# A change to a kernel

A Trainium2 kernel in raw Bass. Each change is traced through the code before it is run; then its result is given, and at the end why.

## The inputs

From the reference program:

~~~python
D_MODEL = 1024
BATCH = 1
SEQ = 128
DEPTH = 2
DEC_BATCH = 1
DEC_SEQ = 128
PAST_LEN = 128
GRID_W = 64
N_MIXERS = 2
N_ATTN_LAYERS = (DEPTH + N_MIXERS - 1) // N_MIXERS
N_CONV_LAYERS = DEPTH // N_MIXERS
N_HEADS = 8
HEAD_DIM = 64
V_DIM = 2 * HEAD_DIM
ROPE_THETA = 10000.0
Q_BLOCK = 128
CONV_WIDTH = 31
N_EXPERTS = 16
N_GROUPS = 4
EXPERTS_PER_GROUP = N_EXPERTS // N_GROUPS
TOP_K = 2
D_EXPERT = 512
EPS = 1e-6
kernel_name = 'hybrid_diffattn_conformer_moe_prefix_dit_step'
_drawn_inputs = setup_inputs
def setup_inputs(seed: int = 0) -> dict:
    key = jax.random.key(seed)
    ks = list(jax.random.split(key, 40))
    def nrm(i, shape, scale):
        return jax.random.normal(ks[i], shape, jnp.float32) * scale
    D = D_MODEL
    return {
        'x_prompt': nrm(0, (BATCH, SEQ, D), 1.0),
        'x_sample': nrm(1, (DEC_BATCH, DEC_SEQ, D), 1.0),
        'cache_k': nrm(2, (DEC_BATCH, N_ATTN_LAYERS, PAST_LEN, N_HEADS, 2 * HEAD_DIM), 1.0),
        'cache_v': nrm(3, (DEC_BATCH, N_ATTN_LAYERS, PAST_LEN, N_HEADS, V_DIM), 1.0),
        'c': nrm(4, (DEC_BATCH, D), 1.0),
        'c_ctx': nrm(5, (D,), 1.0),
        'norm1_g': 1.0 + nrm(6, (DEPTH, D), 0.02),
        'norm2_g': 1.0 + nrm(7, (DEPTH, D), 0.02),
        'ada_w': nrm(8, (DEPTH, D, 6 * D), 0.5 * D ** -0.5),
        'ada_b': nrm(9, (DEPTH, 6 * D), 0.01),
        'attn_w_qkv': nrm(10, (N_ATTN_LAYERS, D, 3 * D), D ** -0.5),
        'attn_w_o': nrm(11, (N_ATTN_LAYERS, D, D), D ** -0.5),
        'attn_lambda_q1': nrm(12, (N_ATTN_LAYERS, HEAD_DIM), 0.1),
        'attn_lambda_k1': nrm(13, (N_ATTN_LAYERS, HEAD_DIM), 0.1),
        'attn_lambda_q2': nrm(14, (N_ATTN_LAYERS, HEAD_DIM), 0.1),
        'attn_lambda_k2': nrm(15, (N_ATTN_LAYERS, HEAD_DIM), 0.1),
        'attn_subln_g': 1.0 + nrm(16, (N_ATTN_LAYERS, V_DIM), 0.02),
        'conv_w_pw1': nrm(17, (N_CONV_LAYERS, D, 2 * D), D ** -0.5),
        'conv_b_pw1': nrm(18, (N_CONV_LAYERS, 2 * D), 0.01),
        'conv_w_dw': nrm(19, (N_CONV_LAYERS, CONV_WIDTH, D), CONV_WIDTH ** -0.5),
        'conv_b_dw': nrm(20, (N_CONV_LAYERS, D), 0.01),
        'conv_ln_g': 1.0 + nrm(21, (N_CONV_LAYERS, D), 0.02),
        'conv_ln_b': nrm(22, (N_CONV_LAYERS, D), 0.01),
        'conv_w_pw2': nrm(23, (N_CONV_LAYERS, D, D), D ** -0.5),
        'conv_b_pw2': nrm(24, (N_CONV_LAYERS, D), 0.01),
        'router_w': nrm(25, (D, N_EXPERTS), D ** -0.5),
        'router_bias': nrm(26, (N_EXPERTS,), 0.01),
        'moe_w_gate': nrm(27, (DEPTH, N_EXPERTS, D, D_EXPERT), D ** -0.5),
        'moe_w_up': nrm(28, (DEPTH, N_EXPERTS, D, D_EXPERT), D ** -0.5),
        'moe_w_down': nrm(29, (DEPTH, N_EXPERTS, D_EXPERT, D), D_EXPERT ** -0.5),
        'final_norm_g': 1.0 + nrm(30, (D,), 0.02),
    }
def setup_inputs(seed=0):
    import zlib
    import numpy as np
    out = dict(_drawn_inputs(seed))
    spreads = {}
    factors = {'norm1_g': 2.8,
     'attn_lambda_q2': 8.396,
     'attn_subln_g': 3.379,
     'conv_b_pw1': 18.183,
     'conv_b_dw': 11.588,
     'conv_ln_g': 10.573,
     'conv_ln_b': 30.456,
     'conv_b_pw2': 8.0,
     'final_norm_g': 7.506,
     'cache_k': 8.0,
     'cache_v': 8.0}
    for name, (base, spread) in spreads.items():
        noise = np.random.default_rng([zlib.crc32(name.encode()), seed]).standard_normal(out[name].shape)
        drawn = base * np.exp(spread * noise) if base else spread * noise
        out[name] = jnp.asarray(drawn.astype(out[name].dtype))
    for name, factor in factors.items():
        out[name] = (out[name] * factor).astype(out[name].dtype)
    return out
~~~

## The kernel

This version passes the check below. Parts that the changes do not touch are left out, as marked.

~~~python
from contextlib import ExitStack
import numpy as np
import concourse.bass as bass
from concourse import mybir
F32 = mybir.dt.float32
F32R = mybir.dt.float32r
I32 = mybir.dt.int32
ALU = mybir.AluOpType
ACT = mybir.ActivationFunctionType
AX = mybir.AxisListType.X
P = 128
D = 1024
DC = D // P
T = 128
HT = T // 2
NH = 8
HD = 64
NE = 16
NG = 4
FE = 512
FC = FE // P
# ... lines 22 to 24 left out
LAMBDA_INIT = 0.2
# ... lines 26 to 32 left out
ADA_BLOCKS = 12
QKV_BLOCKS = 12
WO_BLOCKS = 4
# ... lines 36 to 41 left out
BASE_PROJ = [BASE_ADA1[k] + ADA_BLOCKS for k in range(2)]
BASE_ADA2 = [BASE_PROJ[0] + QKV_BLOCKS, BASE_PROJ[1] + PW1_BLOCKS]
BASE_OUT = [BASE_ADA2[k] + ADA_BLOCKS for k in range(2)]
BASE_MOE = [BASE_OUT[0] + WO_BLOCKS, BASE_OUT[1] + PW2_BLOCKS]
# ... lines 46 to 59 left out
V_BPW1, V_BDW, V_LNG, V_LNB, V_SUB, V_ALL = 0, 16, 24, 32, 40, 41
# ... lines 61 to 81 left out
def expert_place(e, what):
    kind, half = "GDU".index(what[0]), int(what[1])
    if e == 0:
        return (0, None, 2)[kind] + half
    return 6 * e - 2 + (half if e == NE else 2 * kind + half)
NATIVE = "U1"
NOT_SPLIT = {BASE_MOE[k] + expert_place(e, NATIVE) for k in range(2) for e in range(NE)}
for k in range(2):
    NOT_SPLIT |= set(range((BASE_ADA2[0], BASE_PROJ[1])[k], BASE_MOE[k]))
SPLIT = [n for n in range(BASE_MOE[1] + MOE_BLOCKS) if n not in NOT_SPLIT]
SPLITS = 10
HI_SLOT = {n: 3 + (n - BASE_PROJ[0]) % 2 if BASE_PROJ[0] <= n < BASE_ADA2[0]
           else sum(n0 <= b < n for b in SPLIT) % HI
           for n0, n1 in zip([0] + BASE_PROJ[:1] + BASE_MOE[:1] + BASE_ADA1[1:] + BASE_MOE[1:],
                             BASE_PROJ[:1] + BASE_MOE[:1] + BASE_ADA1[1:] + BASE_MOE[1:] + [BASE_MOE[1] + MOE_BLOCKS])
           for n in SPLIT if n0 <= n < n1}
def split_index(n):
# ... lines 99 to 105 stand in the diff
    with ctx:
        base = 16512
        place = [base]
# ... lines 109 to 120 left out
        x = sb("x", [P, 2, D])
# ... lines 122 to 147 left out
        cache_v_sb = at("cache_v_sb", moe_at, [P, D])
# ... lines 149 to 151 left out
        cache_k_sb = at("cache_k_sb", split_at + 40960, [P, D])
# ... lines 153 to 179 left out
        chan = sb("chan", [P, V_ALL])
        wdw = sb("wdw", [P, DC, KW])
        cond = sb("cond", [P, 2, DC])
        silu_c = sb("silu_c", [P, 2, DC])
        lam_in = at("lam_in", mod_at + 20480, [P, 4, HD])
        lam = sb("lam", [P, 8])
# ... lines 186 to 196 left out
        bank = [ctx.enter_context(nc.psum_tensor(f"bank{i}", [P, 512], F32)) for i in range(8)]
        ACC, G, U, DN, X = bank[0:4], bank[4], bank[5], bank[6], bank[7]
        def sem(name):
            return ctx.enter_context(nc.semaphore(name))
# ... lines 201 to 206 stand in the diff
        act_chain, dve_chain = sem("act_chain"), sem("dve_chain")
        cond_silu, condT_ready = sem("cond_silu"), sem("condT_ready")
        ada_mm, part_evac, ada_evac = sem("ada_mm"), sem("part_evac"), sem("ada_evac")
        ada_gmm, ada_gcopy = sem("ada_gmm"), sem("ada_gcopy")
        ada2_evac, scale2_done = sem("ada2_evac"), sem("scale2_done")
        condM_ready = sem("condM_ready")
        chan_mm, chan_ready = sem("chan_mm"), sem("chan_ready")
        lam_sums, lam_exp = sem("lam_sums"), sem("lam_exp")
        ssq, ms_ready, rms_ready, h_ready = sem("ssq"), sem("ms_ready"), sem("rms_ready"), sem("h_ready")
        hT_low = sem("hT_low")
        hT_mm, hT_act, hT_dve = sem("hT_mm"), sem("hT_act"), sem("hT_dve")
        x_mix, x_add, x_moe = sem("x_mix"), sem("x_add"), sem("x_moe")
        qkv_c, qkv_l, roped = sem("qkv_c"), sem("qkv_l"), sem("roped")
        qk_mm, qkT_act, qkT_dve = sem("qk_mm"), sem("qkT_act"), sem("qkT_dve")
        scores_mm, max_done, exp_done = sem("scores_mm"), sem("max_done"), sem("exp_done")
        combined, pT_mm, pT_evac = sem("combined"), sem("pT_mm"), sem("pT_evac")
        pv_mm, o_evac, o_normed, oT_mm, oT_evac = (sem("pv_mm"), sem("o_evac"), sem("o_normed"),
                                                   sem("oT_mm"), sem("oT_evac"))
        sub_ms, sub_rms = sem("sub_ms"), sem("sub_rms")
        wdw_mm, wdw_ready, sig_done, u_done = sem("wdw_mm"), sem("wdw_ready"), sem("sig_done"), sem("u_done")
        pads_zero, conv_dve = sem("pads_zero"), sem("conv_dve")
        sum_mm, centred, squared, var_mm = sem("sum_mm"), sem("centred"), sem("squared"), sem("var_mm")
        var_ready, std_ready, scaled, conv_silu = (sem("var_ready"), sem("std_ready"), sem("scaled"),
                                                   sem("conv_silu"))
        logits_mm, scores_ready, assigned, pos_mm, routed = (
            sem("logits_mm"), sem("scores_ready"), sem("assigned"), sem("pos_mm"), sem("routed"))
        p2_built, gathered, xs_hi, xs_lo = sem("p2_built"), sem("gathered"), sem("xs_hi"), sem("xs_lo")
        g_low, g_folded = sem("g_low"), sem("g_folded")
        u_low, u_folded, silu_done = sem("u_low"), sem("u_folded"), sem("silu_done")
        sel_mm, sel_evac, act_done, actT_mm = sem("sel_mm"), sem("sel_evac"), sem("act_done"), sem("actT_mm")
        as_hi, as_lo = sem("as_hi"), sem("as_lo")
        yh_done, yl_done, scat = sem("yh_done"), sem("yl_done"), sem("scat")
        over = [{n: sem(f"over{k}_{n}") for n in ("w", "pe", "act", "dve")} for k in range(2)]
        fin_mm = sem("fin_mm")
# ... lines 241 to 244 left out
        def high(sc, n, i=None):
            wait_block(sc, n, i)
            before = [b for b in SPLIT if b < n and HI_SLOT[b] == HI_SLOT[n]]
            if before:
                sc.wait_ge(pe_used, lin(i, RING, before[-1] + 1))
            sc.activation(w_hi[:, HI_SLOT[n], :, :], ring[:, n % RING, :, :], ACT.Copy).then_inc(hi_done, 1)
        def low(ve, n, i=None):
            k = split_index(n)
            ve.wait_ge(hi_done, lin(i, SPLITS, k + 1))
            ve.tensor_tensor(w_lo[n % RING][:, :, :], ring[:, n % RING, :, :], w_hi[:, HI_SLOT[n], :, :],
                             ALU.subtract).then_inc(lo_done, 1)
        def lin(i, per_i, const):
            return const if i is None else i * per_i + const
        def ada_block(layer, n):
            src = a["ada_w"][layer].rearrange("(p c) n -> p c n", c=DC)
            g, hf = n // 2, n % 2
            return src[:, 4 * hf:4 * hf + 4, g * 512:(g + 1) * 512]
        def qkv_block(n):
            src = a["attn_w_qkv"][0].rearrange("(p c) n -> p c n", c=DC)
            g, hf = n // 2, n % 2
            return src[:, 4 * hf:4 * hf + 4, g * 512:(g + 1) * 512]
        def wo_block(n):
            src = a["attn_w_o"][0].rearrange("(c p) n -> p c n", p=P)
# ... lines 268 to 270 left out
        def pw1_block(n):
            src = a["conv_w_pw1"][0].rearrange("(p c) n -> p c n", c=DC)
            g, hf = PW1_ORDER[n // 2], n % 2
            return src[:, 4 * hf:4 * hf + 4, g * 512:(g + 1) * 512]
        def pw2_block(n):
            src = a["conv_w_pw2"][0].rearrange("(c p) n -> p c n", p=P)
            g, hf = n // 2, n % 2
            return src[:, 4 * hf:4 * hf + 4, g * 512:(g + 1) * 512]
        def expert_block(layer, e, what):
            half = int(what[1])
            if what[0] == "D":
                src = a["moe_w_down"][layer, e].rearrange("(p c) n -> p c n", c=FC)
                return src[:, :, 512 * half:512 * half + 512]
            src = a["moe_w_gate" if what[0] == "G" else "moe_w_up"][layer, e].rearrange("(p c) f -> p c f", c=DC)
            return src[:, 4 * half:4 * half + 4, :]
        def mixed(dram, t, g):
            return dram[t * HT:(t + 1) * HT, :]
        xp, xl = a["x_prompt"][0], a["x_sample"][0]
        def transposed(tens, q, t):
            return tens[:, 4 * q:4 * q + 4, :, t * HT:(t + 1) * HT]
        def evac_transposed(copy, ni, t, q):
            src = bank[2 * t + q][:, :]
            if ni % 2:
                return copy(hTm[:, 4 * q:4 * q + 4, t, :], src.rearrange("p (c i) -> p c i", c=4))
            return copy(transposed(hT if ni else hT_hi, q, t), src.rearrange("p (c g i) -> p c g i", c=4, g=2))
        def ada2_bank(layer, n):
            return bank[ADA2_BANKS[layer][n % len(ADA2_BANKS[layer])]]
        def qk_target(m):
# ... lines 299 to 308 stand in the diff
            (rows[32:34, :], a["final_norm_g"].rearrange("(r n) -> r n", n=512)),
            (rows[34:36, :], a["conv_b_pw2"][0].rearrange("(r n) -> r n", n=512)),
        ]
        SMALL = [
# ... lines 313 to 319 left out
            (lam_in[:, 0, :], a["attn_lambda_q1"][0].partition_broadcast(P)),
            (lam_in[:, 1, :], a["attn_lambda_k1"][0].partition_broadcast(P)),
# ... lines 322 to 327 stand in the diff
            def load(n, src, i=None):
                sp.dma_start(ring[:, n % RING, :, :], src).then_inc(landed[n % RING], 16)
            def free(n, i=None):
                if n >= 0:
                    sp.wait_ge(pe_used, lin(i, RING, n + 1))
            def moe_stream(layer):
                def expert_step(e0, i=None):
                    e = lin(i, 2, e0)
                    for what in ("G0", "G1", "D0", "D1", "U0", "U1"):
                        if (what[0] == "D" and e0 == 0) or (what[0] != "D" and e0 == NE):
                            continue
                        n = BASE_MOE[layer] + expert_place(e0, what)
                        free(n - RING, i)
                        load(n, expert_block(layer, e - 1 if what[0] == "D" else e, what))
                expert_step(0)
                expert_step(1)
                with sp.Fori(0, 6) as i:
# ... lines 345 to 348 left out
            def overflow(layer):
                sp.wait_ge(routed, 3 * layer + 3)
                n_over = sp.value_load(flag[0:1, 0:1], min_val=0, max_val=1)
                with sp.If(n_over > 0):
                    o = over[layer]
                    for r in range(OVER):
                        with sp.Fori(0, NE) as e:
# ... lines 356 to 363 stand in the diff
                    free(BASE_ADA1[layer] + n - RING)
                    load(BASE_ADA1[layer] + n, ada_block(layer, n))
                for n in range(n_proj):
                    free(BASE_PROJ[layer] + n - RING)
                    load(BASE_PROJ[layer] + n, proj(n))
# ... lines 369 to 376 left out
            sp.wait_ge(h_ready, 10)
            for t in range(2):
                sp.dma_start(mixed(y_prompt[0], t, 0), h[0:HT, t, :]).then_inc(out_y, 16)
                sp.dma_start(mixed(y_sample[0], t, 1), h[HT:P, t, :]).then_inc(out_y, 16)
            sp.wait_ge(out_y, 64)
            sp.wait_ge(out_kv, 32)
        @block.tensor
        def _(pe):
# ... lines 385 to 387 left out
            def adaln(layer):
# ... lines 389 to 402 left out
                        mm.then_inc(pe_used, 1)
                def fold(n):
# ... lines 405 to 410 stand in the diff
                    if n in (2, 3):
                        row_bcast(bank[4 + n][:, :], R_G1[layer] + n - 2, True).then_inc(ada_gmm, 1)
# ... lines 413 to 437 left out
            def transpose_h(ni):
                for t in range(2):
                    pe.wait_ge(h_ready, 2 * ni + t + 1)
# ... lines 441 to 445 left out
                        mm.then_inc(hT_mm, 1)
                pe.wait_ge(hT_act, 2 * ni + 2)
# ... lines 448 to 453 stand in the diff
                    for hf in range(2):
                        b = BASE_PROJ[0] + 2 * n + hf
# ... lines 456 to 466 left out
            def qk_transposes():
                pe.wait_ge(qkv_c, 6)
                pe.wait_ge(in_cache_k, 16)
                for m, (what, g, q) in enumerate(QK_ITEMS):
# ... lines 471 to 474 left out
                    for k in range(4):
                        hd = 4 * q + k
                        src = (cache_k_sb[:, hd * P:(hd + 1) * P] if what == 2
# ... lines 478 to 483 left out
                pe.wait_ge(in_cache_v, 16)
# ... lines 485 to 550 left out
            def convolution():
# ... lines 552 to 556 left out
                b0 = BASE_PROJ[1]
# ... lines 558 to 583 left out
                pe.wait_ge(conv_silu, DC)
# ... lines 585 to 610 left out
            def experts(layer):
                eo, b0 = NE * layer, BASE_MOE[layer]
# ... lines 613 to 704 left out
            def overflow(layer):
                o = over[layer]
                n_over = pe.value_load(flag[0:1, 0:1], min_val=0, max_val=1)
                with pe.If(n_over > 0):
                    for r in range(OVER):
                        with pe.Fori(0, NE) as e:
# ... lines 711 to 736 left out
                            for hf, out in enumerate((DN, X)):
# ... lines 738 to 747 left out
            pe.wait_ge(in_first, IN_FIRST)
            for layer in range(2):
                adaln(layer)
                pe.wait_ge(ada_evac, 6 * layer + 6)
                pe.wait_ge(ada_gcopy, 2 * layer + 2)
# ... lines 753 to 759 stand in the diff
                else:
                    convolution()
                pe.wait_ge(x_mix, 4 * layer + 4)
# ... lines 763 to 772 left out
        def _(sc):
            def square_sums(ni):
                for t in range(2):
                    sc.activation(h[:, t, :], x[:, t, :], ACT.Square,
                                  accum_out=stat[:, t:t + 1]).then_inc(ssq, 1)
                sc.wait_ge(ms_ready, ni + 1)
                sc.activation(stat[:, 4:6], stat[:, 2:4], ACT.Sqrt).then_inc(rms_ready, 1)
            def evac_hT(ni):
                for q in range(2):
                    sc.wait_ge(hT_mm, 4 * ni + q + 1)
                    evac_transposed(lambda o, i_: sc.activation(o, i_, ACT.Copy), ni, 0, q).then_inc(hT_act, 1)
            def adaln(layer):
# ... lines 785 to 796 left out
                for n in range(8):
                    if n < 6:
                        high(sc, BASE_ADA1[layer] + 2 * n)
                        high(sc, BASE_ADA1[layer] + 2 * n + 1)
                    if 1 <= n < 7:
# ... lines 802 to 807 stand in the diff
                              .broadcast_to([P, DC, 2, HT]), ACT.Copy).then_inc(condM_ready, 1)
            def ada2_copy(layer, n):
                sc.wait_ge(pe_used, BASE_ADA2[layer] + 2 * n + 2)
                sc.activation(mod[:, 3 + n // 2, (n % 2) * 512:(n % 2) * 512 + 512],
# ... lines 812 to 818 stand in the diff
                        continue
                    n -= 1
                    sc.wait_ge(pe_used, BASE_PROJ[0] + 2 * n + 2)
# ... lines 822 to 825 left out
                sc.dma_start(new_k, qkv[:, 0, D:2 * D]).then_inc(out_kv, 16)
                sc.dma_start(new_v, qkv[:, 0, 2 * D:3 * D]).then_inc(out_kv, 16)
# ... lines 828 to 866 left out
                for m in range(4):
                    g, q = m // 2, m % 2
                    sc.wait_ge(oT_mm, m + 1)
# ... lines 870 to 875 stand in the diff
                    sc.wait_ge(pe_used, BASE_PROJ[1] + 4 * q + 4)
                    if cc >= 2:
                        sc.wait_ge(u_done, cc - 1)
                    sc.activation(sig[:, cc % 2, :], bank[4 * q + 2 + k // 2][:, (k % 2) * 256:(k % 2) * 256 + 256],
                                  ACT.Sigmoid, bias=chan[:, V_BPW1 + DC + cc:V_BPW1 + DC + cc + 1])\
# ... lines 881 to 889 left out
                for c in range(DC):
                    sc.activation(conv_act[:, c, :, :, :].rearrange("p t g i -> p g t i"),
# ... lines 892 to 897 stand in the diff
                    par = e0 % 2
                    sc.wait_ge(gathered, lin(i, 2, eo + e0 + 1))
                    if eo + e0 >= 2:
                        sc.wait_ge(pe_used, lin(i, RING, b0 + (expert_place(e0 - 2, "U1") + 1 if e0 >= 2 else 0)))
                    sc.activation(xs[:, par, :, 0:SLOTS], X[:, :].rearrange("p (c s) -> p c s", c=DC),
                                  ACT.Copy).then_inc(xs_hi, 1)
                def expert_step(e0, i=None):
                    ahead = blocks_ahead(e0)
                    def split():
                        n = next(ahead)
                        if n is not None:
                            high(sc, b0 + n, i)
                    if e0:
                        sc.wait_ge(pe_used, lin(i, RING, b0 + expert_place(e0 - 1, "U1") + 1))
# ... lines 912 to 915 left out
                    if e0 < NE:
                        sc.wait_ge(pe_used, lin(i, RING, b0 + expert_place(e0, "G1") + 1))
# ... lines 918 to 920 left out
                    if e0:
                        sc.wait_ge(actT_mm, lin(i, 2, eo + e0))
                        if eo + e0 >= 2:
                            sc.wait_ge(pe_used, lin(i, RING, b0 + (expert_place(e0 - 1, "D1") + 1 if e0 >= 2 else 0)))
# ... lines 925 to 941 left out
                    if e0 < NE:
# ... lines 943 to 947 left out
                        sc.activation(selT[:, e0 % 2, :, :], X[:, 0:2 * P], ACT.Copy).then_inc(sel_evac, 1)
                        sc.activation(gate_slot[:, :], X[:, 2 * P:2 * P + 1], ACT.Copy).then_inc(sel_evac, 1)
                    split()
                def high_result(e0, hf, i=None):
                    sc.wait_ge(pe_used, lin(i, RING, b0 + expert_place(e0, f"D{hf}") + 1))
# ... lines 953 to 961 stand in the diff
                with sc.Fori(0, 6) as i:
                    expert_step(2, i)
# ... lines 964 to 966 left out
            def overflow(layer):
                o = over[layer]
                n_over = sc.value_load(flag[0:1, 0:1], min_val=0, max_val=1)
                with sc.If(n_over > 0):
                    for r in range(OVER):
# ... lines 972 to 997 stand in the diff
                    convolution()
                sc.wait_ge(x_mix, 4 * layer + 4)
                square_sums(2 * layer + 1)
                evac_hT(2 * layer + 1)
# ... lines 1002 to 1005 left out
                overflow(layer)
            sc.wait_ge(x_moe, 2)
# ... lines 1008 to 1013 stand in the diff
        @block.vector
        def _(ve):
            chain = [0]
            def link(ins):
                chain[0] += 1
                ins.then_inc(dve_chain, 1)
                ve.wait_ge(dve_chain, chain[0])
            def adaln(layer):
# ... lines 1022 to 1025 left out
                for g in range(2):
# ... lines 1027 to 1029 left out
                    ve.tensor_tensor(condT[:, :, 2 * g + 1, :], c32, condT[:, :, 2 * g, :],
                                     ALU.subtract).then_inc(condT_ready, 1)
                def finish(n):
                    ve.wait_ge(ada_mm, 6 * layer + n + 1)
                    dst = mod[:, n // 2, (n % 2) * 512:(n % 2) * 512 + 512]
                    src = bank[2 + n % 4][:, :]
                    if n in (2, 3):
                        ve.wait_ge(ada_gcopy, 2 * layer + n - 1)
                        ins = ve.scalar_tensor_tensor(out=dst, in0=src, scalar=1.0, in1=dst,
                                                      op0=ALU.add, op1=ALU.mult)
                    else:
                        ins = ve.tensor_copy(dst, src)
                    ins.then_inc(ada_evac, 1)
                for n in range(8):
                    if n < 6:
                        low(ve, BASE_ADA1[layer] + 2 * n)
# ... lines 1046 to 1051 stand in the diff
                    cols = slice(q * 512, (q + 1) * 512)
                    ve.scalar_tensor_tensor(out=mod[:, 4, cols], in0=mod[:, 4, cols], scalar=1.0,
                                            in1=bank[2 + q][:, :], op0=ALU.add, op1=ALU.mult)\
                      .then_inc(scale2_done, 1)
            def rms(ni):
                ve.wait_ge(ssq, 2 * ni + 2)
# ... lines 1058 to 1066 stand in the diff
                    ve.wait_ge(ada_evac, 6 * layer + 4)
                for t in range(2):
# ... lines 1069 to 1074 stand in the diff
            def add_gated(layer, gate):
                for n in range(2):
                    ve.wait_ge(pe_used, BASE_MOE[layer] - 2 + 2 * n)
                    for t in range(2):
                        cols = slice(n * 512, (n + 1) * 512)
# ... lines 1080 to 1088 stand in the diff
                        for q in range(2):
                            for t in range(2):
                                ve.wait_ge(hT_mm, 4)
                                ve.wait_ge((hT_act, hT_dve)[t], q + 1)
# ... lines 1093 to 1098 stand in the diff
                    ve.tensor_copy(qkv[:, 1, n * 512:(n + 1) * 512], bank[5 + 2 * (n % 2)][:, :]).then_inc(qkv_l, 1)
                ve.wait_ge(qkv_l, 6)
                qk = qkv[:, 1, 0:2 * D].rearrange("p (n a two f) -> p n a two f", n=32, a=2, two=2)
# ... lines 1102 to 1105 left out
                ve.tensor_tensor(s1, x1, sin, ALU.mult)
                link(ve.tensor_tensor(s2, x2, sin, ALU.mult))
                ve.tensor_tensor(x1, x1, cos, ALU.mult)
                link(ve.tensor_tensor(x2, x2, cos, ALU.mult))
                ve.tensor_tensor(x1, x1, s2, ALU.subtract)
                ve.tensor_tensor(x2, x2, s1, ALU.add).then_inc(roped, 1)
# ... lines 1112 to 1117 left out
                for un in range(2 * NH + 1):
                    if un < 2 * NH:
# ... lines 1120 to 1126 left out
                        ve.tensor_scalar(stat[:, 8 + 2 * b:10 + 2 * b], stat[:, 48 + 2 * b:50 + 2 * b],
                                         -HD ** -0.5, None, ALU.mult).then_inc(max_done, 1)
                    if un:
# ... lines 1130 to 1133 left out
                        link(ve.reciprocal(stat[:, 52 + 2 * b:54 + 2 * b], stat[:, 12 + 2 * b:14 + 2 * b]))
                        link(ve.tensor_tensor(stat[:, 53 + 2 * b:54 + 2 * b], stat[:, 53 + 2 * b:54 + 2 * b],
                                              lam[:, 4:5], ALU.mult))
                        link(ve.tensor_scalar(probs[:, b, 256:256 + w], probs[:, b, 256:256 + w],
                                              stat[:, 53 + 2 * b:54 + 2 * b], None, ALU.mult))
                        ve.scalar_tensor_tensor(out=probs[:, b, 0:w], in0=probs[:, b, 0:w],
                                                scalar=stat[:, 52 + 2 * b:53 + 2 * b],
                                                in1=probs[:, b, 256:256 + w], op0=ALU.mult,
                                                op1=ALU.subtract).then_inc(combined, 1)
                ve.wait_ge(o_evac, 2 * NH)
                link(ve.tensor_tensor(o_sq[:, :, :], h[:, :, :], h[:, :, :], ALU.mult))
                link(ve.reduce_sum(stat[:, 16:32], o_sq[:, :, :].rearrange("p g (n e) -> p (g n) e", n=NH), AX))
                ve.tensor_scalar(stat[:, 16:32], stat[:, 16:32], 1.0 / P, EPS, ALU.mult, ALU.add).then_inc(sub_ms, 1)
                ve.wait_ge(sub_rms, 1)
                link(ve.reciprocal(stat[:, 56:72], stat[:, 32:48]))
                o = h[:, :, :].rearrange("p g (n e) -> p (g n) e", n=NH)
# ... lines 1150 to 1155 stand in the diff
                        c = 4 * q + ci
                        if k:
                            ve.wait_ge(conv_dve, 4 * (KW * q + k - 1) + ci + 1)
                        shifted = u_pad[:, c, :, k:k + T]
                        if k == 0:
                            ins = ve.tensor_scalar(conv[:, c, :, :], shifted, wdw[:, c, 0:1],
                                                   chan[:, V_BDW + c:V_BDW + c + 1], ALU.mult, ALU.add)
                        else:
                            ins = ve.scalar_tensor_tensor(out=conv[:, c, :, :], in0=shifted,
                                                          scalar=wdw[:, c, k:k + 1], in1=conv[:, c, :, :],
                                                          op0=ALU.mult, op1=ALU.add)
                        ins.then_inc(conv_dve, 1)
            def convolution():
                ve.wait_ge(wdw_mm, 1)
                ve.tensor_copy(wdw[:, :, :], X[:, 0:DC * KW].rearrange("p (c k) -> p c k", c=DC))\
                  .then_inc(wdw_ready, 1)
                ve.wait_ge(pads_zero, 2)
                for cc in range(DC):
                    q, k = cc // 4, cc % 4
                    ve.wait_ge(sig_done, cc + 1)
                    ve.scalar_tensor_tensor(out=u_pad[:, cc, :, PAD:PAD + T],
                                            in0=bank[4 * q + k // 2][:, (k % 2) * 256:(k % 2) * 256 + 256]
                                            .rearrange("p (g i) -> p g i", g=2),
                                            scalar=chan[:, V_BPW1 + cc:V_BPW1 + cc + 1],
                                            in1=sig[:, cc % 2, :].rearrange("p (g i) -> p g i", g=2),
                                            op0=ALU.add, op1=ALU.mult).then_inc(u_done, 1)
# ... lines 1182 to 1185 left out
                link(ve.tensor_scalar(mean[:, :], bank[0][:, 0:256], 1.0 / D, None, ALU.mult))
                all_c = conv[:, :, :, :].rearrange("p c g i -> p c (g i)")
                ve.tensor_tensor(all_c, all_c, mean[:, :].unsqueeze(1).broadcast_to([P, DC, 2 * T]),
                                 ALU.subtract).then_inc(centred, 1)
                ve.wait_ge(var_mm, 1)
                ve.wait_ge(centred, 1)
                ve.tensor_scalar(mean[:, :], bank[1][:, 0:256], 1.0 / D, EPS, ALU.mult, ALU.add)\
                  .then_inc(var_ready, 1)
                ve.wait_ge(std_ready, 1)
                link(ve.reciprocal(rstd_c[:, :], rstd_c[:, :]))
# ... lines 1196 to 1201 stand in the diff
                link(ve.tensor_tensor(scratch, v, top.unsqueeze(2).broadcast_to(shape), ALU.is_equal))
                link(ve.tensor_tensor(scratch, scratch, prio.unsqueeze(1).broadcast_to(shape), ALU.mult))
                link(ve.tensor_reduce(top, scratch, AX, ALU.max))
                link(ve.tensor_tensor(out, scratch, top.unsqueeze(2).broadcast_to(shape), ALU.is_equal))
            def routing(layer):
# ... lines 1207 to 1212 left out
                link(ve.tensor_tensor(sel, score, bias_b[:, :].unsqueeze(1).broadcast_to([P, 2, NE]), ALU.add))
                s = rs[:, 1, :].rearrange("p (g k) -> p g k", k=4)
                pair = rs[:, 2:4, :].rearrange("p a b -> p (a b)")[:, 0:48].rearrange("p (g k) -> p g k", k=6)
                ve.tensor_tensor(pair[:, :, 0:2], s[:, :, 0:4:2], s[:, :, 1:4:2], ALU.add)
                ve.tensor_tensor(pair[:, :, 2:4], s[:, :, 0:2], s[:, :, 2:4], ALU.add)
                ve.tensor_tensor(pair[:, :, 4:5], s[:, :, 0:1], s[:, :, 3:4], ALU.add)
# ... lines 1219 to 1229 left out
                ve.tensor_tensor(asg[:, :, :], one, two, ALU.add).then_inc(assigned, 1)
# ... lines 1231 to 1234 left out
                ve.tensor_tensor(gates[:, :, :], row(11), rs[:, 7, 2:4].unsqueeze(2).broadcast_to([P, 2, NE]),
                                 ALU.mult).then_inc(routed, 1)
                link(ve.tensor_scalar(row(9), asg[:, :, :], -FAR, FAR, ALU.mult, ALU.add))
                ve.wait_ge(pos_mm, layer + 1)
                ve.tensor_tensor(pos[:, :, :], row(9), U[:, 0:2 * NE].rearrange("p (t e) -> p t e", t=2),
                                 ALU.add).then_inc(routed, 1)
# ... lines 1241 to 1244 left out
            def experts(layer):
                eo, b0 = NE * layer, BASE_MOE[layer]
# ... lines 1247 to 1256 left out
                def low_tokens(e0, i=None):
                    par = e0 % 2
                    ve.wait_ge(xs_hi, lin(i, 2, eo + e0 + 1))
                    ve.tensor_tensor(xs[:, par, :, SLOTS:P], X[:, :].rearrange("p (c s) -> p c s", c=DC),
                                     xs[:, par, :, 0:SLOTS], ALU.subtract).then_inc(xs_lo, 1)
                def low_result(e0, hf, i=None):
                    ve.wait_ge(yh_done, lin(i, 4, 2 * (eo + e0 - 1) + hf + 1))
                    ve.tensor_tensor(yl[:, hf, :], DN[:, :], yh[:, hf, :], ALU.subtract).then_inc(yl_done, 1)
                def expert_step(e0, i=None):
# ... lines 1266 to 1270 left out
                    if e0:
# ... lines 1272 to 1274 left out
                        ve.tensor_tensor(u_sum[:, :], U[0:SLOTS, :], u_lo[:, :], ALU.add).then_inc(u_folded, 1)
# ... lines 1276 to 1280 left out
                        ve.scalar_tensor_tensor(out=act[0:SLOTS, :], in0=g_silu[:, :], scalar=gate_slot[0:SLOTS, :],
                                                in1=u_sum[:, :], op0=ALU.mult, op1=ALU.mult).then_inc(act_done, 1)
# ... lines 1283 to 1285 left out
                    if e0 < NE:
# ... lines 1287 to 1289 left out
                        ve.tensor_tensor(g_sum[:, :], G[0:SLOTS, :], g_lo[:, :], ALU.add).then_inc(g_folded, 1)
                    if e0:
                        ve.wait_ge(as_hi, lin(i, 2, eo + e0))
                        ve.tensor_tensor(actT[:, :, SLOTS:P],
                                         X[:, :].rearrange("p (c s) -> p c s", c=FC)[:, :, 0:SLOTS],
                                         actT[:, :, 0:SLOTS], ALU.subtract).then_inc(as_lo, 1)
# ... lines 1296 to 1302 left out
                    split()
                    if e0:
                        low_result(e0, 1, i)
# ... lines 1306 to 1313 stand in the diff
                with ve.Fori(0, 6) as i:
                    expert_step(2, i)
# ... lines 1316 to 1319 left out
                for t in range(2):
                    for hf in range(2):
                        cols = slice(hf * 512, (hf + 1) * 512)
                        link(ve.tensor_tensor(moe_tmp[:, 2 * t + hf, :], ACC[2 * t + hf][:, :], mod[:, 5, cols],
                                              ALU.mult))
                        ve.tensor_tensor(x[:, t, cols], x[:, t, cols], moe_tmp[:, 2 * t + hf, :],
                                         ALU.add).then_inc(x_add, 1)
                ve.wait_ge(x_add, 4 * layer + 4)
            def overflow(layer):
                o = over[layer]
                n_over = ve.value_load(flag[0:1, 0:1], min_val=0, max_val=1)
                with ve.If(n_over > 0):
                    ve.memset(over_g[SLOTS:P, 1, :], 0.0).then_inc(o["dve"], 1)
                    for r in range(OVER):
                        with ve.Fori(0, NE) as e:
# ... lines 1335 to 1362 left out
                            for hf, y in enumerate((DN, X)):
                                sig_step(ve.tensor_copy(over_y[:, hf * 512:(hf + 1) * 512], y[0:SLOTS, :]))
                            pe_at(5)
                            for t in range(2):
                                for hf in range(2):
                                    cols = slice(hf * 512, (hf + 1) * 512)
                                    sig_step(ve.tensor_tensor(over_t[:, t, cols], ACC[2 * t + hf][:, :],
                                                              mod[:, 5, cols], ALU.mult))
                            for t in range(2):
                                for hf in range(2):
                                    cols = slice(hf * 512, (hf + 1) * 512)
                                    sig_step(ve.tensor_tensor(x[:, t, cols], x[:, t, cols],
# ... lines 1375 to 1403 stand in the diff
            rms(4)
            ve.wait_ge(fin_mm, 1)
            for t in range(2):
                for q in range(2):
                    cols = slice(q * 512, (q + 1) * 512)
                    ins = ve.scalar_tensor_tensor(out=h[:, t, cols], in0=x[:, t, cols],
                                                  scalar=stat[:, 6 + t:7 + t], in1=bank[4 + q][:, :],
                                                  op0=ALU.mult, op1=ALU.mult)
                ins.then_inc(h_ready, 1)
_INS = ['x_prompt', 'x_sample', 'cache_k', 'cache_v', 'c', 'c_ctx', 'norm1_g', 'norm2_g', 'ada_w', 'ada_b',
# ... lines 1414 to 1434 left out
~~~

## The check

Each version is built for the chip and then run in the instruction-level simulator with its race detector on. The run must end, and the outputs must be finite and agree with the reference within bounds. A version can fail by a data race, a semaphore race, a deadlock, NaN or inf, wrong values, a read of memory that it has not written, or a refusal by the build. The simulator fills memory that was never written with NaN and refuses most reads of bytes that still belong to an earlier tile.

## Change 1, to the kernel above

~~~diff
--- before.py
+++ after.py
@@ -99,7 +99,7 @@
     return sum(b < n for b in SPLIT)
 def blocks_ahead(e):
     for step, what in ((e, "D1"), (e, "U0"), (e, "U1"), (e + 1, "G0"), (e + 1, "G1"), (e + 1, "D0")):
-        exists = what != NATIVE and step <= NE and (step > 0 if what[0] == "D" else step < NE)
+        exists = (e > 0 or step > 0) and what != NATIVE and step <= NE and (step > 0 if what[0] == "D" else step < NE)
         yield expert_place(step, what) if exists else None
 def trunk_kernel(nc, a, y_prompt, y_sample, new_k, new_v):
     ctx = ExitStack()
@@ -201,6 +201,7 @@
         landed = [sem(f"landed{i}") for i in range(RING)]
         pe_used = sem("pe_used")
         hi_done, lo_done = sem("hi_done"), sem("lo_done")
+        in_cond = sem("in_cond")
         in_first, in_x, in_vec = sem("in_first"), sem("in_x"), sem("in_vec")
         in_cache_k, in_cache_v, in_wdw = sem("in_cache_k"), sem("in_cache_v"), sem("in_wdw")
         out_kv, out_y = sem("out_kv"), sem("out_y")
@@ -299,10 +300,12 @@
             what, g, q = QK_ITEMS[m]
             return (ckT[:, 4 * q:4 * q + 4, :] if what == 2
                     else (qT, kT)[what][:, 4 * q:4 * q + 4, g, :])
+        COND = [
+            (cond[:, 0, :], a["c_ctx"].rearrange("(p c) -> p c", c=DC)),
+            (cond[:, 1, :], a["c"][0].rearrange("(p c) -> p c", c=DC)),
+        ]
         FIRST = [
             (cst[:, :], a["consts"]),
-            (cond[:, 0, :], a["c_ctx"].rearrange("(p c) -> p c", c=DC)),
-            (cond[:, 1, :], a["c"][0].rearrange("(p c) -> p c", c=DC)),
             (rows[0:24, :], a["ada_b"].rearrange("l (r n) -> (l r) n", n=512)),
             (rows[24:28, :], a["norm1_g"].rearrange("l (r n) -> (l r) n", n=512)),
             (rows[28:32, :], a["norm2_g"].rearrange("l (r n) -> (l r) n", n=512)),
@@ -322,6 +325,7 @@
             (lam_in[:, 2, :], a["attn_lambda_q2"][0].partition_broadcast(P)),
             (lam_in[:, 3, :], a["attn_lambda_k2"][0].partition_broadcast(P)),
         ]
+        X_ROWS = [(x[HT * g:HT * g + HT, t, :], mixed((xp, xl)[g], t, g)) for t in range(2) for g in range(2)]
         IN_FIRST, IN_VEC = 16 * len(FIRST), 16 * len(SMALL)
         @block.sync
         def _(sp):
@@ -356,8 +360,8 @@
                             sp.wait_ge(o["dve"], e * OV_DVE + (r * NE * OV_DVE + 1))
                             for j, what in enumerate(("G0", "G1", "U0", "U1", "D0", "D1")):
                                 sp.dma_start(over_w[:, j, :, :], expert_block(layer, e, what)).then_inc(o["w"], 16)
-            for dst, src in FIRST:
-                sp.dma_start(dst, src).then_inc(in_first, 16)
+            for dst, src in COND:
+                sp.dma_start(dst, src).then_inc(in_cond, 16)
             for layer, proj, n_proj, out, n_out in ((0, qkv_block, QKV_BLOCKS, wo_block, WO_BLOCKS),
                                                     (1, pw1_block, PW1_BLOCKS, pw2_block, PW2_BLOCKS)):
                 for n in range(ADA_BLOCKS):
@@ -405,6 +409,8 @@
                     pe.wait_ge(part_evac, 6 * layer + n + 1)
                     if n >= 4:
                         pe.wait_ge(ada_evac, 6 * layer + n - 3)
+                    if n == 0 and layer == 0:
+                        pe.wait_ge(in_first, IN_FIRST)
                     row_bcast(bank[2 + n % 4][:, :], R_ADA[layer] + n, False)
                     pe.matmul(bank[2 + n % 4][:, :], cst[:, C_FOLD:C_FOLD + P], ada_part[:, n % 2, :],
                               start=False, stop=True).then_inc(ada_mm, 1)
@@ -448,6 +454,8 @@
                 pe.wait_ge(hT_dve, 2 * ni + 2)
             def qkv_proj():
                 for n in range(6):
+                    if n == 1:
+                        pe.wait_ge(chan_ready, 2)
                     if n >= 2:
                         pe.wait_ge(qkv_c, n - 1)
                         pe.wait_ge(qkv_l, n - 1)
@@ -753,7 +761,6 @@
                 if layer == 0:
                     pe.wait_ge(in_vec, IN_VEC)
                     pe.transpose(X[:, 0:V_ALL], chan_rows[:, :], ident[0:V_ALL, 0:V_ALL]).then_inc(chan_mm, 1)
-                    pe.wait_ge(chan_ready, 2)
                 transpose_h(2 * layer)
                 if layer == 0:
                     attention()
@@ -802,6 +809,18 @@
                         part(n - 1)
                     if n >= 2:
                         weights(n - 2)
+                    if n == 4:
+                        if layer == 0:
+                            sc.wait_ge(in_x, 64)
+                        square_sums(2 * layer)
+                if layer == 0:
+                    high(sc, BASE_PROJ[0])
+                    high(sc, BASE_PROJ[0] + 1)
+            def first_experts_high(layer):
+                if layer == 0:
+                    sc.wait_ge(out_kv, 32)
+                for what in ("G0", "G1", "U0"):
+                    high(sc, BASE_MOE[layer] + expert_place(0, what))
             def ada2_cond(layer):
                 sc.wait_ge(pe_used, BASE_ADA2[layer])
                 sc.activation(condM[:, :, :, :], silu_c[:, :, :].rearrange("p g c -> p c g").unsqueeze(3)
@@ -812,7 +831,7 @@
                               ada2_bank(layer, n)[:, :], ACT.Copy).then_inc(ada2_evac, 1)
             def attention():
                 for n in range(7):
-                    if n < 6:
+                    if 1 <= n < 6:
                         high(sc, BASE_PROJ[0] + 2 * n)
                         high(sc, BASE_PROJ[0] + 2 * n + 1)
                     if n == 0:
@@ -870,6 +889,7 @@
                     sc.activation(oT[:, 4 * q:4 * q + 4, :, g * HT:(g + 1) * HT],
                                   bank[m][:, :].rearrange("p (c t i) -> p c t i", c=4, t=2),
                                   ACT.Copy, scale=chan[:, V_SUB:V_SUB + 1]).then_inc(oT_evac, 1)
+                first_experts_high(0)
             def convolution():
                 for cc in range(DC):
                     q, k = cc // 4, cc % 4
@@ -892,6 +912,7 @@
                                   conv[:, c, :, :].rearrange("p g (t i) -> p g t i", t=2),
                                   ACT.Silu, bias=chan[:, V_LNB + c:V_LNB + c + 1],
                                   scale=chan[:, V_LNG + c:V_LNG + c + 1]).then_inc(conv_silu, 1)
+                first_experts_high(1)
             def experts(layer):
                 eo, b0 = NE * layer, BASE_MOE[layer]
                 def high_tokens(e0, i=None):
@@ -953,9 +974,6 @@
                     if eo + e0 >= 2:
                         sc.wait_ge(scat, lin(i, 4, 2 * (eo + e0 - 2) + hf + 1))
                     sc.activation(yh[:, hf, :], DN[:, :], ACT.Copy).then_inc(yh_done, 1)
-                sc.wait_ge(out_kv, 32)
-                high(sc, b0)
-                high(sc, b0 + 1)
                 high_tokens(0)
                 expert_step(0)
                 expert_step(1)
@@ -972,26 +990,17 @@
                         with sc.Fori(0, NE) as e:
                             sc.wait_ge(o["pe"], e * OV_PE + (r * NE * OV_PE + 2))
                             sc.activation(over_g[0:SLOTS, 0, :], G[0:SLOTS, :], ACT.Silu).then_inc(o["act"], 1)
-            for dst, src in SMALL:
-                sc.dma_start(dst, src).then_inc(in_vec, 16)
-            for t in range(2):
-                sc.dma_start(x[0:HT, t, :], mixed(xp, t, 0)).then_inc(in_x, 16)
-                sc.dma_start(x[HT:P, t, :], mixed(xl, t, 1)).then_inc(in_x, 16)
-            sc.dma_start(cache_v_sb[:, :], a["cache_v"][0, 0].rearrange("t h e -> t (h e)")).then_inc(in_cache_v, 16)
-            sc.dma_start(cache_k_sb[:, :], a["cache_k"][0, 0].rearrange("t h e -> t (h e)")).then_inc(in_cache_k, 16)
-            sc.wait_ge(in_first, IN_FIRST)
+            sc.wait_ge(in_cond, 32)
             sc.activation(silu_c[:, :, :], cond[:, :, :], ACT.Silu).then_inc(cond_silu, 1)
             for layer in range(2):
                 adaln(layer)
                 if layer:
                     sc.wait_ge(pe_used, BASE_PROJ[1])
                     sc.dma_start(wdw_rows[:, :], a["conv_w_dw"][0]).then_inc(in_wdw, 16)
-                else:
+                evac_hT(2 * layer)
+                if layer == 0:
                     sc.wait_ge(lam_sums, 2)
                     sc.activation(lam[:, 2:4], lam[:, 0:2], ACT.Exp).then_inc(lam_exp, 1)
-                    sc.wait_ge(in_x, 64)
-                square_sums(2 * layer)
-                evac_hT(2 * layer)
                 if layer == 0:
                     attention()
                 else:
@@ -1008,6 +1017,11 @@
             square_sums(4)
         @block.gpsimd
         def _(pool):
+            for loads, landed_sem in ((FIRST, in_first), (X_ROWS, in_x), (SMALL, in_vec)):
+                for dst, src in loads:
+                    pool.dma_start(dst, src).then_inc(landed_sem, 16)
+            pool.dma_start(cache_k_sb[:, :], a["cache_k"][0, 0].rearrange("t h e -> t (h e)")).then_inc(in_cache_k, 16)
+            pool.dma_start(cache_v_sb[:, :], a["cache_v"][0, 0].rearrange("t h e -> t (h e)")).then_inc(in_cache_v, 16)
             pool.wait_ge(pe_used, BASE_PROJ[1])
             for lo in (0, PAD + T):
                 pool.memset(u_pad[:, :, :, lo:lo + PAD], 0.0).then_inc(pads_zero, 1)
@@ -1046,6 +1060,15 @@
                         low(ve, BASE_ADA1[layer] + 2 * n + 1)
                     if n >= 2:
                         finish(n - 2)
+                    if n == 5:
+                        rms(2 * layer)
+                        norm_rows(2 * layer)
+                if layer == 0:
+                    low(ve, BASE_PROJ[0])
+                    low(ve, BASE_PROJ[0] + 1)
+            def first_experts_low(layer):
+                for what in ("G0", "G1", "U0"):
+                    low(ve, BASE_MOE[layer] + expert_place(0, what))
             def ada2_scale(layer):
                 ve.wait_ge(ada_gmm, 4 * layer + 4)
                 for q in range(2):
@@ -1058,9 +1081,8 @@
                 ve.tensor_scalar(stat[:, 2:4], stat[:, 0:2], 1.0 / D, EPS, ALU.mult, ALU.add).then_inc(ms_ready, 1)
                 ve.wait_ge(rms_ready, ni + 1)
                 link(ve.reciprocal(stat[:, 6:8], stat[:, 4:6]))
-            def norm_mod(ni):
+            def norm_rows(ni):
                 layer, w = ni // 2, ni % 2
-                rms(ni)
                 if w:
                     ve.wait_ge(scale2_done, 2 * layer + 2)
                 else:
@@ -1069,6 +1091,7 @@
                     link(ve.scalar_tensor_tensor(out=h[:, t, :], in0=x[:, t, :], scalar=stat[:, 6 + t:7 + t],
                                                  in1=mod[:, 3 * w + 1, :], op0=ALU.mult, op1=ALU.mult))
                     ve.tensor_tensor(h[:, t, :], h[:, t, :], mod[:, 3 * w, :], ALU.add).then_inc(h_ready, 1)
+            def evac_hT(ni):
                 for q in range(2):
                     ve.wait_ge(hT_mm, 4 * ni + 2 + q + 1)
                     evac_transposed(ve.tensor_copy, ni, 1, q).then_inc(hT_dve, 1)
@@ -1080,9 +1103,21 @@
                         link(ve.tensor_tensor(h[:, t, cols], bank[4 + 2 * n + t][:, :], mod[:, gate, cols], ALU.mult))
                         ve.tensor_tensor(x[:, t, cols], x[:, t, cols], h[:, t, cols], ALU.add).then_inc(x_mix, 1)
                 ve.wait_ge(x_mix, 4 * layer + 4)
+            def vectors():
+                ve.wait_ge(in_vec, IN_VEC)
+                for k in range(2):
+                    link(ve.tensor_tensor(lam_in[:, 2 * k, :], lam_in[:, 2 * k, :], lam_in[:, 2 * k + 1, :], ALU.mult))
+                    ve.reduce_sum(lam[:, k:k + 1], lam_in[:, 2 * k, :], AX).then_inc(lam_sums, 1)
+                ve.wait_ge(lam_exp, 1)
+                link(ve.scalar_tensor_tensor(out=lam[:, 4:5], in0=lam[:, 2:3], scalar=LAMBDA_INIT, in1=lam[:, 3:4],
+                                             op0=ALU.add, op1=ALU.subtract))
+                ve.wait_ge(chan_mm, 1)
+                ve.tensor_copy(chan[:, 0:V_SUB], X[:, 0:V_SUB]).then_inc(chan_ready, 1)
+                ve.tensor_scalar(chan[:, V_SUB:V_ALL], X[:, V_SUB:V_ALL], 1.0 - LAMBDA_INIT, None, ALU.mult)\
+                  .then_inc(chan_ready, 1)
             def attention():
                 for n in range(7):
-                    if n < 6:
+                    if 1 <= n < 6:
                         low(ve, BASE_PROJ[0] + 2 * n)
                         low(ve, BASE_PROJ[0] + 2 * n + 1)
                     if n == 0:
@@ -1093,6 +1128,7 @@
                                 ve.tensor_tensor(transposed(hT_lo, q, t),
                                                  bank[2 * t + q][:, :].rearrange("p (c g i) -> p c g i", c=4, g=2),
                                                  transposed(hT_hi, q, t), ALU.subtract).then_inc(hT_low, 1)
+                        vectors()
                         continue
                     n -= 1
                     ve.wait_ge(pe_used, BASE_PROJ[0] + 2 * n + 2)
@@ -1150,6 +1186,7 @@
                 ve.tensor_tensor(o, o, stat[:, 56:72].unsqueeze(2).broadcast_to([P, 16, P]), ALU.mult)\
                   .then_inc(o_normed, 1)
                 ada2_scale(0)
+                first_experts_low(0)
             def depthwise(q):
                 for k in range(KW):
                     for ci in range(4):
@@ -1196,6 +1233,7 @@
                 ve.tensor_tensor(all_c, all_c, rstd_c[:, :].unsqueeze(1).broadcast_to([P, DC, 2 * T]),
                                  ALU.mult).then_inc(scaled, 1)
                 ada2_scale(1)
+                first_experts_low(1)
             def first_max(out, v, n, prio, scratch, top):
                 shape = [P, 2, n]
                 link(ve.tensor_reduce(top, v, AX, ALU.max))
@@ -1306,8 +1344,6 @@
                     split()
                 ve.memset(act[SLOTS:P, :], 0.0)
                 build_p2(0)
-                low(ve, b0)
-                low(ve, b0 + 1)
                 low_tokens(0)
                 expert_step(0)
                 expert_step(1)
@@ -1375,29 +1411,17 @@
                                                               over_t[:, t, cols], ALU.add))
                             assert done[0] == OV_DVE
                 ve.memset(lam[:, 7:8], 0.0).then_inc(x_moe, 1)
-            def vectors():
-                ve.wait_ge(in_vec, IN_VEC)
-                for k in range(2):
-                    link(ve.tensor_tensor(lam_in[:, 2 * k, :], lam_in[:, 2 * k, :], lam_in[:, 2 * k + 1, :], ALU.mult))
-                    ve.reduce_sum(lam[:, k:k + 1], lam_in[:, 2 * k, :], AX).then_inc(lam_sums, 1)
-                ve.wait_ge(lam_exp, 1)
-                link(ve.scalar_tensor_tensor(out=lam[:, 4:5], in0=lam[:, 2:3], scalar=LAMBDA_INIT, in1=lam[:, 3:4],
-                                             op0=ALU.add, op1=ALU.subtract))
-                ve.wait_ge(chan_mm, 1)
-                ve.tensor_copy(chan[:, 0:V_SUB], X[:, 0:V_SUB]).then_inc(chan_ready, 1)
-                ve.tensor_scalar(chan[:, V_SUB:V_ALL], X[:, V_SUB:V_ALL], 1.0 - LAMBDA_INIT, None, ALU.mult)\
-                  .then_inc(chan_ready, 1)
             for layer in range(2):
                 adaln(layer)
-                if layer == 0:
-                    vectors()
-                norm_mod(2 * layer)
+                evac_hT(2 * layer)
                 if layer == 0:
                     attention()
                 else:
                     convolution()
                 add_gated(layer, 2)
-                norm_mod(2 * layer + 1)
+                rms(2 * layer + 1)
+                norm_rows(2 * layer + 1)
+                evac_hT(2 * layer + 1)
                 routing(layer)
                 experts(layer)
                 overflow(layer)
~~~

### Trace

1. Hunks in order.
 - `blocks_ahead`: for `e == 0` the step-0 entries (`D1`, `U0`, `U1`) yield None.
 - New semaphore `in_cond`. `COND` is split off from `FIRST`, so `IN_FIRST` is 16 times a shorter list. `X_ROWS` is new and covers `x`.
 - SP issues only `COND` before its stream.
 - PE: a wait on `in_first` before the first `row_bcast` of the fold; `chan_ready` moves from before `transpose_h` to `n == 1` of `qkv_proj`.
 - ACT `adaln`: `square_sums(2 * layer)` at `n == 4`, with `in_x` before it for layer 0; `high` of `BASE_PROJ[0]` and the next block at the end. `first_experts_high` (G0, G1, U0) comes at the end of attention and convolution, replacing two `high` calls in `experts`. ACT's start-up DMAs are removed, and `lam_exp` moves after `evac_hT`.
 - Pool issues `FIRST`, `X_ROWS`, `SMALL`, `cache_k` and `cache_v`.
 - DVE `adaln`: `rms` and `norm_rows` at `n == 5`, two `low` calls at the end. `first_experts_low` is added, `norm_mod` is split, and `vectors()` moves into attention at `n == 0`.

2. `blocks_ahead(0)`. The entries become None, None, None, then `expert_place(1, "G0")`, `"G1"`, `"D0"`. Before, the second was `expert_place(0, "U0")` = 2. `first_experts_high` and `first_experts_low` now cover places 0, 1 and 2 in that order. Place 3 is `U1`, which is in `NOT_SPLIT`. The count per layer and the order of `hi_done` and `lo_done` are therefore unchanged. Closed.

3. Does writing `w_hi` slots 0, 1 and 2 early hit `qkv`, which the special slots 3 and 4 for the projection suggest may be nearby? `qkv` has 2*3072*4 = 24576 bytes, which is exactly three 8192-byte slots, but the placement lines are left out. ACT waits `out_kv` at 32 in `first_experts_high(0)`, and it has already waited `oT_mm` up to 4, behind the PE reads of `qkv` in attention. These lines cover the readers that are printed.

4. Input loads. `silu_c` reads only `cond`, and two DMAs of 16 give `in_cond` 32. The wait before the Silu is for the full 32, as the Trainium skill's DMA page asks (full count, not an intermediate one). PE still has `pe.wait_ge(in_first, IN_FIRST)` at the top, before `adaln(0)`, so the constants are covered too. `X_ROWS` has four DMAs, 64, which matches `sc.wait_ge(in_x, 64)`.

5. `chan_ready` moved. `pe.transpose(X[:, 0:V_ALL], ...)` leaves data in bank 7. `transpose_h` writes `bank[2 * t + q]`, banks 0 to 3. DVE's projection evacuation reads `bank[5 + 2 * (n % 2)]`, so bank 7 returns at `n == 1`, where PE now waits for `chan_ready` 2. For progress, DVE's `vectors()` needs `lam_exp`; ACT gives it after `evac_hT(0)` once `lam_sums` is 2, and that ACT wait stands before ACT's attention. PE's `n == 0` needs blocks `BASE_PROJ[0]` and +1, which both `adaln` functions split. No cycle here.

6. ACT's `adaln(0)` by hand. Each trip with `n < 6` issues `high(2n)` and `high(2n+1)`, each incrementing `hi_done` by 1.
 - n = 0: blocks 0, 1; `hi_done` reaches 2.
 - n = 1: blocks 2, 3; reaches 4.
 - n = 4: blocks 8, 9; reaches 10. Then part 3, weights 2, `sc.wait_ge(in_x, 64)` and `square_sums(0)`.
 Within `square_sums(0)`, ACT issues two Squares, taking `ssq` to 2, and then `sc.wait_ge(ms_ready, ni + 1)`, which is `ms_ready >= 1`. `high(10)` and `high(11)` belong to n = 5, behind that wait on the same in-order stream.

7. Who raises `ms_ready` to 1? The only printed increment is in DVE's `rms`: `ve.tensor_scalar(stat[:, 2:4], ...).then_inc(ms_ready, 1)`. The first call is now `rms(2 * layer)` under `if n == 5:` in DVE's `adaln`.
 DVE's trips are:
 - n = 0: `low` of blocks 0 and 1.
 - n = 4: `low` of blocks 8 and 9, then `finish(2)`.
 - n = 5: `low(ve, BASE_ADA1[layer] + 10)`, then block 11, then `finish(3)`, and only then `rms(0)`.

8. Does `low` of block 10 need ACT's `high` of block 10? `ve.wait_ge(hi_done, lin(i, SPLITS, k + 1))` with `k = split_index(n)`. `SPLIT` starts at block 0, and `NOT_SPLIT` holds only `U1` blocks and the ranges from `BASE_ADA2[0]` and `BASE_PROJ[1]` up to the MoE bases. The twelve ADA1 blocks of layer 0 are thus split. `BASE_ADA1` is on an unseen line, but `BASE_PROJ[0] = BASE_ADA1[0] + ADA_BLOCKS` and the slot ranges starting at 0 fit a base of 0. So k = 10 and the wait is for `hi_done >= 11`. Even with another base, block 10's index is one more than block 9's, and `hi_done` stops at block 9's value.

9. Could something else break the loop? `hi_done` is incremented only in `high`, and `high` is called only on ACT. The `ms_ready` wait cannot be met by an earlier `rms`, because the old `norm_mod(2 * layer)` call was removed and the others come after `adaln`. The cycle is: ACT at `ms_ready >= 1` needs DVE's `rms(0)`; DVE at `hi_done >= 11` needs ACT's `high` of block 10; that instruction is behind ACT's wait. It depends on no timing. The old order had `square_sums` after the whole ACT loop and `norm_mod` after the whole DVE loop, so all twelve highs were issued first.

10. Remaining places.
 - Reading `x` in layer 1 at n = 4: the unseen part lines and `pe_used` gates decide, and the run does not get there.
 - `norm_rows(0)` reads `mod` parts 0 and 1, which need `finish(0)` to `finish(3)`. At n = 5 DVE has issued `finish(3)`, and `ve.wait_ge(ada_evac, 6 * layer + 4)` matches its four increments.
 - `lam_in` lies over `mod[:, 5, :]` (5*4096 = 20480). DVE's later `chan_ready` increments put its `lam_in` reads ahead of PE's `n == 1`, well before the ada2 writes that follow.
 - `low` of the first expert blocks precedes `add_gated`. PE's output projection uses unsplit blocks, so it does not wait for those.

11. The first fault met is the circular wait of steps 6 to 9, in the first layer's `adaln`, before any output. It holds on every schedule. No race or bad read is established ahead of it: the Squares write `h` after `in_x`, though the placement of `h` is not printed. The forecast is a hang, with ACT waiting on `ms_ready` and DVE on `hi_done`.

Verdict before the run: it deadlocks (chance of passing: 3 in 100).

### Result

The version deadlocked.

~~~text
DeadlockException: Deadlock detected!
simulate(): machine quiescent with 42 timeline(s) still parked — deadlock:
  core 0 I-170: parked on SemWait { wait: SyncWait { sync_type: semaphore, id: 112, ant_name: Some("pe_used"), wait_mode: sem_ge_imm, wait_value: Some(11), wait_reg: None }, receive_overhead_ns: 0 }
  core 0 I-4365: parked on SemWait { wait: SyncWait { sync_type: semaphore, id: 141, ant_name: Some("ms_ready"), wait_mode: sem_ge_imm, wait_value: Some(1), wait_reg: None }, receive_overhead_ns: 8 }
  core 0 I-5497: parked on SemWait { wait: SyncWait { sync_type: semaphore, id: 112, ant_name: Some("pe_used"), wait_mode: sem_ge_imm, wait_value: Some(148), wait_reg: None }, receive_overhead_ns: 35 }
  core 0 I-5536: parked on SemWait { wait: SyncWait { sync_type: semaphore, id: 113, ant_name: Some("hi_done"), wait_mode: sem_ge_imm, wait_value: Some(11), wait_reg: None }, receive_overhead_ns: 7 }
  core 0 I-900: parked on SemWait { wait: SyncWait { sync_type: semaphore, id: 114, ant_name: Some("lo_done"), wait_mode: sem_ge_imm, wait_value: Some(11), wait_reg: None }, receive_overhead_ns: 29 }
[cut]
~~~

## Trying a fix

Steps 6 to 9 found this cycle: the message parks one wait at `ms_ready` 1, one at `hi_done` 11 and PE at `lo_done` 11. A repair must put `rms` ahead of `low` of block 10; `norm_rows` still needs `finish(3)`, so it stays at `n == 5`.

~~~diff
--- before.py
+++ after.py
@@ -1061,6 +1061,7 @@
                     if n >= 2:
                         finish(n - 2)
+                    if n == 4:
+                        rms(2 * layer)
                     if n == 5:
-                        rms(2 * layer)
                         norm_rows(2 * layer)
                 if layer == 0:
~~~

The parked `hi_done` 11 wait shows that DVE passed `finish(2)` while ACT stood at `ms_ready`, so `rms` at `n == 4` is reachable. `ssq` then comes from the Squares already issued, and ACT goes on to block 10. No count changes. The risk is a second fault: the early `w_hi` and `w_lo` writes of the first experts may overlie attention or convolution buffers, whose placement is left out, and the moved loads were never exercised fully. Chance of passing: 70 in 100.

The patched version failed with a data race.

~~~text
RaceCondition: Single-core race (core 0)
WRITE(w_hi_62) without proper synchronization with prior op READ(conv_98) which is Activation instruction #402, but this WRITE is only synchronized with Activation instructions through #401.
Prior Instruction I-5085 : ACT Activation wait:S[scaled]>=1 out=[dt.float32@conv_act_100_set:[[2048, 128], [64, 2], [128, 2], [1, 64]]] in=[dt.float32@conv_98_set:[[2048, 128], [1, 256]], dt.float32@chan_118_set+32:[[41, 128], [1, 1]], dt.float32@chan_118_set+24:[[41, 128], [1, 1]], 0] func=ActivationFunctionType.Silu  update:S[conv_silu]++1
Current Instruction I-5098 : ACT Activation wait:S[pe_used]>=148 out=[dt.float32r@w_hi_62_set+2048:[[10240, 128], [1, 2048]]] in=[dt.float32@ring_49_set+10240:[[24576, 128], [1, 2048]], 0, 1, 0] func=ActivationFunctionType.Copy  update:S[hi_done]++1
~~~

### A second try, on top of the first

The first fault is gone; this race was hidden behind it. `conv_act` at its start and `chan` columns 32 and 24 make the prior read the Silu of `c` 0. The write is `w_hi` slot 1: `BASE_MOE[1]` is 172, ring offset 10240 is slot 5, so the block is 173, G1. Its `pe_used` 148 covers only block 147, the slot's last user. So `conv` overlies slot 1, and `first_experts_high(1)`, which the change adds, writes it with no wait on `conv_silu`. Waiting for 8 there would cure this pair, but later readers such as PE's of `conv_act` likely share the region, whose placement is left out. `pe_used` at `BASE_MOE[1]` covers both: PE waits for all of `conv_silu` before that projection. `low` follows through `hi_done`.

~~~diff
--- before.py
+++ after.py
@@ -820,4 +820,6 @@
                 if layer == 0:
                     sc.wait_ge(out_kv, 32)
+                else:
+                    sc.wait_ge(pe_used, BASE_MOE[layer])
                 for what in ("G0", "G1", "U0"):
                     high(sc, BASE_MOE[layer] + expert_place(0, what))
~~~

The wait puts every convolution read by ACT and PE ahead of the early splits, which still precede `add_gated` and routing. A new cycle would need PE's second output half to wait for `add_gated`; the four result banks are distinct, so that is unlikely. Layer 0 already ran its routing and experts with the same `w_hi` slots and, as 40 and 172 agree modulo 12, the same ring slots. Left-out lines of the convolution remain the risk. Chance of passing: 86 in 100.

The patched version passed the check.

The run confirms both patches together in the simulator; the patched version was not run on a chip. The second cures the race but orders more than the reported pair needs, giving up layer 1's overlap of the first expert splits with the output projection. That `conv_act` shares the region was a guess: its placement is left out, so the printed code does not settle whether PE's reads need the wider wait. "A rep​air must" is too strong: `square_sums` at `n == 5` would also break the cycle. "covers only block 147" is false: it covers every block up to 147.

## Why change 1 failed

The rule for the hang comes from the code: each wait's only increment stood behind the other wait in an in-order stream. Before the change `square_sums` and `norm_mod` followed both loops, so every ADA1 `high` was issued first.

A second fault lay behind it. A write over bytes that alias another tensor has to be ordered after that tensor's last reads, on the same engine too; this comes from the detector's report. The wait in `high` covers only the blocks up to the slot's last user and knows nothing of `conv`. Before the change these `high` calls stood in `experts`, behind `x_mix` and hence behind the whole output projection. In layer 0 the early splits had `out_kv` and the `oT_mm` waits ahead of them; layer 1 had no counterpart.

A chip would hang on the first fault too: the Trainium skill's page on debugging hangs names unsatisfiable semaphore waits as a cause. Not run there.

The trace in hindsight. The forecast of a hang was right. Steps 6 to 8 decided it, and step 9 closed the cycle by showing that no other line raises either semaphore.

Step 8 rested on an unseen `BASE_ADA1`, inferred to start at 0; the printed 11 fits that. Step 3 asked what the early `w_hi` writes overlie, but only for `qkv` in layer 0. The same question for layer 1 finds `conv`, which the trace left unasked and the second run reported. Step 10 left layer 1's read of `x` at `n == 4` open; the patched version runs through it and passes in the simulator.

To carry over. When a two-way handshake is moved inside loops that already pass work between two in-order engines, write both engines' trips side by side and check that neither side's half stands behind a wait for work the other issues only after its own half. When a buffer's writes are moved earlier, also list, for every layer, what else lives in its bytes and which wait covers the last reader.
